# A change to a kernel

A Trainium2 kernel in Tile. Each change is traced through the code before it is run; then its result is given, and at the end why.

## The inputs

From the reference program:

~~~python
D_MODEL = 2048
BATCH = 1
SEQ = 256
DEPTH = 1
HEAD_DIM = 128
N_HEADS_DSA = 8
N_HEADS_MOBA = 8
KV_LATENT = 256
IDX_HEADS = 16
IDX_DIM = 64
DSA_TOPK_MAX = 256
MOBA_BLOCK = 256
MOBA_TOPK_MAX = 3
N_MEM = 256
N_HEADS_MEM = 4
D_FF = -(-8 * D_MODEL // (3 * 256)) * 256
ATTN_Q_BLOCK = 128
MOBA_Q_BLOCK = 64
DSA_WIDTH = N_HEADS_DSA * HEAD_DIM
MOBA_WIDTH = N_HEADS_MOBA * HEAD_DIM
MEM_WIDTH = N_HEADS_MEM * HEAD_DIM
SPLIT_SIZES = (DSA_WIDTH, KV_LATENT, IDX_HEADS * IDX_DIM, IDX_DIM, IDX_HEADS,
               MOBA_WIDTH, MOBA_WIDTH, MOBA_WIDTH, D_MODEL, D_MODEL)
IN_WIDTH = sum(SPLIT_SIZES)
ALPHA = (2.0 * DEPTH) ** 0.25
BETA = (8.0 * DEPTH) ** -0.25
LN_EPS = 1e-5
kernel_name = 'hybrid_dsa_moba_gated_deepnorm'
_drawn_inputs = setup_inputs
def setup_inputs(seed: int = 0) -> dict:
    key = jax.random.key(seed)
    ks = jax.random.split(key, 20)
    f32 = jnp.float32
    def nrm(k, shape, scale):
        return jax.random.normal(k, shape, f32) * scale
    v_off = sum(SPLIT_SIZES[:7])
    col_scale = jnp.ones((IN_WIDTH,), f32).at[v_off:v_off + MOBA_WIDTH].set(BETA)
    kv_scale = jnp.ones((2 * MEM_WIDTH,), f32).at[MEM_WIDTH:].set(BETA)
    return {
        'x': nrm(ks[0], (BATCH, SEQ, D_MODEL), 1.0),
        'mem': nrm(ks[1], (BATCH, N_MEM, D_MODEL), 1.0),
        'w_in': nrm(ks[2], (DEPTH, D_MODEL, IN_WIDTH), D_MODEL ** -0.5) * col_scale,
        'b_gate': nrm(ks[3], (DEPTH, 2, D_MODEL), 0.02),
        'kv_norm_g': 1.0 + nrm(ks[4], (DEPTH, KV_LATENT), 0.02),
        'idx_k_norm_g': 1.0 + nrm(ks[5], (DEPTH, IDX_DIM), 0.02),
        'idx_k_norm_b': nrm(ks[6], (DEPTH, IDX_DIM), 0.02),
        'w_uk': nrm(ks[7], (DEPTH, N_HEADS_DSA, HEAD_DIM, KV_LATENT), HEAD_DIM ** -0.5),
        'w_uv': nrm(ks[8], (DEPTH, N_HEADS_DSA, KV_LATENT, HEAD_DIM), BETA * KV_LATENT ** -0.5),
        'w_o_dsa': nrm(ks[9], (DEPTH, DSA_WIDTH, D_MODEL), BETA * DSA_WIDTH ** -0.5),
        'w_o_moba': nrm(ks[10], (DEPTH, MOBA_WIDTH, D_MODEL), BETA * MOBA_WIDTH ** -0.5),
        'w_out': nrm(ks[11], (DEPTH, D_MODEL, D_MODEL), BETA * D_MODEL ** -0.5),
        'w_q_mem': nrm(ks[12], (DEPTH, D_MODEL, MEM_WIDTH), D_MODEL ** -0.5),
        'w_kv_mem': nrm(ks[13], (DEPTH, D_MODEL, 2 * MEM_WIDTH), D_MODEL ** -0.5) * kv_scale,
        'w_o_mem': nrm(ks[14], (DEPTH, MEM_WIDTH, D_MODEL), BETA * MEM_WIDTH ** -0.5),
        'w_ffn_in': nrm(ks[15], (DEPTH, D_MODEL, 2 * D_FF), BETA * D_MODEL ** -0.5),
        'w_ffn_out': nrm(ks[16], (DEPTH, D_FF, D_MODEL), BETA * D_FF ** -0.5),
        'ln_g': 1.0 + nrm(ks[17], (DEPTH, 3, D_MODEL), 0.02),
        'ln_b': nrm(ks[18], (DEPTH, 3, D_MODEL), 0.02),
    }
def setup_inputs(seed=0):
    import zlib
    import numpy as np
    out = dict(_drawn_inputs(seed))
    spreads = {}
    factors = {'b_gate': 8.0, 'kv_norm_g': 8.0, 'idx_k_norm_g': 8.0, 'idx_k_norm_b': 8.0}
    for name, (base, spread) in spreads.items():
        noise = np.random.default_rng([zlib.crc32(name.encode()), seed]).standard_normal(out[name].shape)
        drawn = base * np.exp(spread * noise) if base else spread * noise
        out[name] = __import__('jax').numpy.asarray(drawn.astype(out[name].dtype))
    for name, factor in factors.items():
        out[name] = (out[name] * factor).astype(out[name].dtype)
    return out
~~~

## The kernel

This version passes the check below. Parts that the changes do not touch are left out, as marked.

~~~python
from contextlib import ExitStack, nullcontext
import numpy as np
import concourse.bass as bass
import concourse.tile as tile
from concourse import mybir
from concourse._compat import with_exitstack
from concourse.masks import make_identity
F32 = mybir.dt.float32
F32R = mybir.dt.float32r
AF = mybir.ActivationFunctionType
ALU = mybir.AluOpType
AX = mybir.AxisListType
P = 128
S = 256
NT = S // P
D = 2048
ND = D // P
HD = 128
NH = 8
LAT = 256
IH = 16
IDIM = 64
TOPK = min(256, S // 4)
NMH = 4
DFF = 5632
C_QD, C_KV, C_QI = 0, 1024, 1280
C_KI, C_QM, C_KM, C_VM = 2304, 2384, 3408, 4432
C_GA, C_GB = 5456, 7504
ALPHA = float(2.0 ** 0.25)
EPS = 1e-5
SCALE = float(HD ** -0.5)
BIG = 1e30
TAKEN = -3e38
KC = 2
NTURN = 2
W = 512
class Side:
    def __init__(self):
        self.queue = []
    def add(self, gen):
        self.queue.append(gen)
    def step(self, n=1):
        while n > 0 and self.queue:
            try:
                next(self.queue[0])
                n -= 1
            except StopIteration:
                self.queue.pop(0)
    def finish(self):
        while self.queue:
            self.step(1)
@with_exitstack
def trunk(ctx: ExitStack, tc: tile.TileContext, a, out: bass.AP):
    nc = tc.nc
    const = ctx.enter_context(tc.tile_pool(name="const", bufs=1))
    big = ctx.enter_context(tc.tile_pool(name="big", bufs=14))
    stream = ctx.enter_context(tc.tile_pool(name="stream", bufs=3))
    work = ctx.enter_context(tc.tile_pool(name="work", bufs=2))
    acc = ctx.enter_context(tc.tile_pool(name="acc", bufs=4, space=bass.MemoryType.PSUM))
    aux = ctx.enter_context(tc.tile_pool(name="aux", bufs=4, space=bass.MemoryType.PSUM))
    dram = ctx.enter_context(tc.tile_pool(name="dram", bufs=6, space=bass.MemoryType.DRAM))
    side = Side()
    last = [None]
    lows = []
    later = []
    def flush():
        for g in list(later):
            try:
                next(g)
            except StopIteration:
                later.remove(g)
    count = [0]
    def nm(s):
        count[0] += 1
        return f"{s}_{count[0]}"
    def b8(dtype=F32R):
        return big.tile([P, D], dtype, tag="b8", name=nm("b8"))
    def ps_aux(dtype=F32):
        return aux.tile([P, W], dtype, tag="aux", name=nm("aux"))
    def ps_acc():
        return acc.tile([P, W], F32, tag="acc", name=nm("acc"))
    def stage(dtype=F32):
        return work.tile([P, W], dtype, tag="stage", name=nm("stage"), bufs=4)
    def f(ap):
        return ap.bitcast(F32)
    class Quad:
        def __init__(self, k=4, t=256):
            self.t = b8()
            self.mixed = False
            self.hi = self.t[:, :1024].rearrange("p (k t) -> p k t", k=k)
            self.lo = self.t[:, 1024:].rearrange("p (k t) -> p k t", k=k)
    def split(hi, lo, src, eng=None):
        nc.scalar.activation(hi, src, AF.Copy)
        return (eng or nc.vector).tensor_tensor(lo, src, f(hi), op=ALU.subtract)
    def behind():
        return tc.issue_after(lows[-1].ins) if lows else nullcontext()
    ident = const.tile([P, P], F32, name="ident")
    make_identity(nc, ident)
    identr = const.tile([P, P], F32R, name="identr")
    nc.vector.tensor_copy(identr, ident)
    mhalf = const.tile([P, 1], F32, name="mhalf")
    nc.gpsimd.memset(mhalf, -0.5)
    dist, dsel = [], []
    for tt in range(NT):
        k = P * (tt + 1)
        di = const.tile([P, k], F32, name=f"dist{tt}")
        nc.gpsimd.iota(di, pattern=[[-1, k]], base=tt * P, channel_multiplier=1,
                       allow_small_or_imprecise_dtypes=True)
        nc.gpsimd.affine_select(out=di, in_=di, pattern=[[-1, k]], compare_op=ALU.is_ge, fill=BIG,
                                base=tt * P, channel_multiplier=1)
        dist.append(di)
        dsel.append(const.tile([P, k], F32, name=f"dsel{tt}"))
    def row_of(src, n, name):
        t = const.tile([P, n], F32, name=name)
        nc.sync.dma_start(t, src.partition_broadcast(P))
        return t
    def bias_chunk(src):
        t = work.tile([P, W], F32, tag="bias", name=nm("bias"), bufs=3)
        nc.sync.dma_start(t, src.partition_broadcast(P))
        return t
    def rstd(dst, var, scale):
        nc.gpsimd.tensor_scalar(dst, var, scale, EPS, op0=ALU.mult, op1=ALU.add)
        nc.gpsimd.tensor_tensor(dst, dst, mhalf, op=ALU.pow)
    def to_quad(q, tt, src):
        p = ps_aux()
        for i in range(4):
            nc.tensor.transpose(p[:, i * P:(i + 1) * P], src[:, i * P:(i + 1) * P], ident)
        sl = slice(tt * P, (tt + 1) * P)
        pv = p.rearrange("p (k t) -> p k t", k=4)
        split(q.hi[:, :, sl], q.lo[:, :, sl], pv)
    def later_quad(q, tt, src):
        to_quad(q, tt, src)
        yield
    def turn(q, src, mixed=True):
        q.mixed = mixed
        yield from turned(q.hi, q.lo, src, mixed)
    def turned(hi, lo, src, mixed):
        n = src.shape[0]
        t = work.tile([P, S // 32, P], F32, tag="turn", name=nm("turn"), bufs=NTURN)[:, :n // 32]
        for i in range(4):
            nc.sync.dma_start(t[32 * i:32 * i + 32], src[:, i * P:(i + 1) * P].rearrange("(t i) c -> i t c", i=32))
        yield
        tr = work.tile([P, 4, S], F32, tag="tr", name=nm("tr"))[:, :, :n]
        v = t.rearrange("p t (j k) -> p k t j", k=4) if mixed else t.rearrange("p t (k j) -> p k t j", k=4)
        with behind():
            for i in range(4):
                nc.vector.transpose(tr[:, i, :], v[:, i])
        nc.scalar.activation(hi, tr, AF.Copy)
        yield
        nc.vector.tensor_tensor(lo, tr, f(hi), op=ALU.subtract)
    def spill():
        return dram.tile([S, W], F32, tag="spill", name=nm("spill"))
    def keep(d, tt, src):
        nc.sync.dma_start(d[tt * P:(tt + 1) * P, :], src)
    def chunk_in(pieces, c, n, held=False, mixed=False, fine=None, eng=None):
        raw = stream.tile([P, KC, W], F32, tag="raw", name=nm("raw"), bufs=5)
        at = 0
        for w in pieces:
            m = w.shape[1]
            if mixed:
                g = c * KC // 4
                rows = w[g * W:(g + 1) * W, :].rearrange("(p k) n -> p k n", k=4)[:, c * KC % 4:c * KC % 4 + KC, :]
            else:
                rows = w[c * KC * P:(c + 1) * KC * P, :].rearrange("(k p) n -> p k n", p=P)
            for k in ([slice(i, i + 1) for i in range(KC)] if fine else [slice(0, KC)]):
                last[0] = nc.sync.dma_start(raw[:, k, at:at + m], rows[:, k, :])
                if fine:
                    next(fine, None)
            at += m
        t = b8() if held else stream.tile([P, D], F32R, tag="hl", name=nm("hl"), bufs=4)
        hi, lo = [t[:, i * KC * W:(i + 1) * KC * W].rearrange("p (k n) -> p k n", k=KC) for i in range(2)]
        for k in ([slice(i, i + 1) for i in range(KC)] if fine else [slice(0, KC)]):
            ins = split(hi[:, k, :n], lo[:, k, :n], raw[:, k, :n], eng)
            if eng is None:
                lows.append(ins)
        return hi, lo
    def chunk_mm(o, act, tt, c, kts, n, w):
        hi, lo = w
        sl = slice(tt * P, (tt + 1) * P)
        for kk in range(KC):
            k = c * KC + kk
            q = act[k // 4]
            xh, xl = q.hi[:, k % 4, sl], q.lo[:, k % 4, sl]
            nc.tensor.matmul(o[:, :n], xh, hi[:, kk, :n], start=k == 0, stop=False)
            nc.tensor.matmul(o[:, :n], xh, lo[:, kk, :n], start=False, stop=False)
            nc.tensor.matmul(o[:, :n], xl, hi[:, kk, :n], start=False, stop=k == kts - 1)
    def product(act, pieces, steps=1, before=None, first=None, seq=0, stream_seq=0, done=None):
        n = sum(w.shape[1] for w in pieces)
        kts = pieces[0].shape[0] // P
        nchunk = kts // KC
        out = [ps_acc() for _ in range(NT)]
        for c in range(nchunk - seq):
            w = chunk_in(pieces, c, n, mixed=act[c * KC // 4].mixed, fine=first if c == 0 else None)
            if first is not None and c == 0:
                for _ in first:
                    pass
            if before is not None:
                before(c)
            for tt in range(NT):
                chunk_mm(out[tt], act, tt, c, kts, n, w)
            flush()
            side.step(steps)
        if seq:
            ws = []
            for i, c in enumerate(range(nchunk - seq, nchunk)):
                ws.append(chunk_in(pieces, c, n, held=i >= stream_seq, mixed=act[c * KC // 4].mixed))
                chunk_mm(out[0], act, 0, c, kts, n, ws[-1])
                side.step(steps)
            done(0, out[0])
            for i, c in enumerate(range(nchunk - seq, nchunk)):
                chunk_mm(out[1], act, 1, c, kts, n, ws[i])
                side.step(steps)
            done(1, out[1])
        elif done is not None:
            for tt in range(NT):
                done(tt, out[tt])
        return out
    def mm3(o, lh, ll, rh, rl, start, stop):
        nc.tensor.matmul(o, lh, rh, start=start, stop=False)
        nc.tensor.matmul(o, lh, rl, start=False, stop=False)
        nc.tensor.matmul(o, ll, rh, start=False, stop=stop)
# ... lines 222 to 224 left out
    raw0 = stream.tile([P, NT, W], F32, tag="raw", name=nm("raw"), bufs=5)
# ... lines 226 to 241 left out
    def latent_weights():
        raw = b8(F32)
        rows = a["w_uk"][0].rearrange("h d c -> (h d) c")
# ... lines 245 to 253 left out
        for cc in range(2):
            q = b8()
            tr = work.tile([P, 4, S], F32, tag="tr", name=nm("tr")).rearrange("p k t -> p (k t)")
# ... lines 257 to 272 left out
    def wide(wsrc, load, tail=2):
        out = [[ps_acc() for _ in range(NT)] for _ in range(2)]
        def mm(g, c, hi, lo):
            x_ = xT[c // 4]
            for tt in range(NT):
                sl = slice(tt * P, (tt + 1) * P)
                mm3(out[g][tt], x_.hi[:, c % 4, sl], x_.lo[:, c % 4, sl], hi[:, g * W:(g + 1) * W],
                    lo[:, g * W:(g + 1) * W], c == 0, c == ND - 1)
        held = []
        for c in range(ND):
            raw = stream.tile([P, 2 * W], F32, tag="raw", name=nm("raw"), bufs=5)
            t = stream.tile([P, D], F32R, tag="hl", name=nm("hl"), bufs=4)
# ... lines 285 to 301 left out
        for g in range(2):
            for h in held:
                mm(g, *h)
            yield out[g]
    qi = []
    for ps in wide(w_in[:, C_QI:C_KI], load_x):
        t = b8().rearrange("p (h t) -> p h t", h=8)
        for tt in range(NT):
            sl = slice(tt * P, (tt + 1) * P)
            qs = work.tile([P, 8, 2, IDIM], F32R, tag="tr", name=nm("tr"))
            pv = ps[tt].rearrange("p (h d) -> p h d", h=8)
            split(qs[:, :, 0, :], qs[:, :, 1, :], pv)
            for i in range(2):
                p = ps_aux(F32R)
# ... lines 316 to 318 left out
                pt = f(p).rearrange("p (h t) -> p h t", h=4)
                nc.scalar.activation(t[:, i * 4:i * 4 + 4, sl], pt, AF.Copy)
        qi.append(t)
    side.add(latent_weights())
    kvg = row_of(a["kv_norm_g"][0], LAT, "kvg")
    kig = row_of(a["idx_k_norm_g"][0], IDIM, "kig")
    kib = row_of(a["idx_k_norm_b"][0], IDIM, "kib")
    widx = const.tile([P, NT, IH], F32, name="widx")
    ckv = [stage()[:, :LAT] for _ in range(NT)]
    ckT = const.tile([P, 2, 2, S], F32R, name="ckT")
    kiA = const.tile([P, S], F32R, name="kiA")
    kiB = const.tile([P, S], F32R, name="kiB")
    ps = product(xT, [w_in[:, C_KV:C_QI], w_in[:, C_KI:C_QM]])
    for tt in range(NT):
        sl = slice(tt * P, (tt + 1) * P)
        p = ps[tt]
        junk = stage()
        ssq = work.tile([P, 1], F32, tag="ssq", name=nm("ssq"))
        nc.scalar.activation(junk[:, :LAT], p[:, :LAT], AF.Square, accum_out=ssq)
        r = work.tile([P, 1], F32, tag="rst", name=nm("rst"))
        rstd(r, ssq, 1.0 / LAT)
        nc.vector.scalar_tensor_tensor(ckv[tt], p[:, :LAT], r, kvg, op0=ALU.mult, op1=ALU.mult)
        st = work.tile([P, 6], F32, tag="st1", name=nm("st1"))
        mv = work.tile([P, 2], F32, tag="mv1", name=nm("mv1"))
        nc.vector.bn_stats(st, p[:, LAT:LAT + IDIM])
        nc.vector.bn_aggr(mv, st)
        r2 = work.tile([P, 1], F32, tag="rst2", name=nm("rst2"))
        rstd(r2, mv[:, 1:2], 1.0)
        kn = work.tile([P, IDIM], F32, tag="kn", name=nm("kn"))
        nc.vector.tensor_scalar(kn, p[:, LAT:LAT + IDIM], mv[:, 0:1], r2, op0=ALU.subtract, op1=ALU.mult)
        nc.vector.tensor_tensor(kn, kn, kig, op=ALU.mult)
        nc.vector.tensor_tensor(kn, kn, kib, op=ALU.add)
        nc.scalar.activation(widx[:, tt, :], p[:, LAT + IDIM:LAT + IDIM + IH], AF.Copy, scale=float(IH ** -0.5))
        ks = work.tile([P, 2, 2, IDIM], F32R, tag="ks", name=nm("ks"), bufs=1)
        nc.vector.tensor_copy(ks[:, 0, 0, :], kn)
        nc.vector.tensor_tensor(ks[:, 0, 1, :], kn, f(ks[:, 0, 0, :]), op=ALU.subtract)
        nc.vector.tensor_copy(ks[:, 1, 1, :], f(ks[:, 0, 0, :]))
        nc.vector.tensor_copy(ks[:, 1, 0, :], f(ks[:, 0, 1, :]))
        pk = ps_aux(F32R)
        for i in range(2):
            nc.tensor.transpose(pk[:, i * P:(i + 1) * P], ks[:, i, :, :].rearrange("p a b -> p (a b)"), identr)
        nc.vector.tensor_copy(kiA[:, sl], f(pk[:, 0:P]))
        nc.vector.tensor_copy(kiB[:, sl], f(pk[:, P:2 * P]))
        pc = ps_aux()
        for cc in range(2):
            nc.tensor.transpose(pc[:, cc * P:(cc + 1) * P], ckv[tt].rearrange("p (c k) -> p k c", k=2)[:, cc], ident)
        split(ckT[:, 0, :, sl], ckT[:, 1, :, sl], pc[:, :2 * P].rearrange("p (c t) -> p c t", c=2))
    khT, vh = [], []
    def latent_heads():
        for g in range(2):
            q = Quad()
            for i in range(2):
                p = ps_aux()
# ... lines 372 to 398 left out
        for tt in range(NT):
# ... lines 400 to 410 left out
    def attention(q, kT, v, bias, slopes, oT, causal):
        width = 384 if causal else 512
        PT = [b8()[:, :4 * width].rearrange("p (h t) -> p h t", h=4) for _ in range(2)]
        ss = []
        for tt in range(NT):
# ... lines 416 to 418 left out
            s = work.tile([P, 4, S], F32, tag="s", name=nm("s"))[:, :, :nk]
            mx = work.tile([P, 4], F32, tag="mx", name=nm("mx"), bufs=4)
            sm = work.tile([P, 4], F32, tag="sm", name=nm("sm"), bufs=4)
# ... lines 422 to 437 left out
        for s, mx, sm, nk in ss:
# ... lines 439 to 441 left out
        for s, mx, sm, nk in ss:
# ... lines 443 to 470 left out
        for tt, (s, mx, sm, nk) in enumerate([] if causal else ss):
# ... lines 472 to 499 left out
        for kt in range(NT):
            while len(v) <= kt:
                yield
            ts = slice(kt * S, (kt + 1) * S)
            for h in range(4):
                hs = slice(h * HD, (h + 1) * HD)
                mm3(ps[h][:, :S], v[kt].hi[:, kt, hs], v[kt].lo[:, kt, hs], PT[0][:, h, ts], PT[1][:, h, ts],
                    kt == 0, kt == 1)
            yield
        for h in range(4):
            split(oT.hi[:, h, :], oT.lo[:, h, :], ps[h][:, :S])
    SLOPES = [2.0 ** (-8.0 * (i + 1) / NH) for i in range(NH)]
    qd = [None, None]
    oTa = [None, None]
    def dsa():
        for tt in range(NT):
            nk = P * (tt + 1)
            per = W // nk
            sl = slice(tt * P, (tt + 1) * P)
            sc = work.tile([P, S], F32, tag="score", name=nm("score"), bufs=1)[:, :nk]
            for b in range(IH // per):
                p = ps_aux()
                for j in range(per):
                    h = b * per + j
                    lhsT = qi[h // 8][:, h % 8, sl]
                    o = p[:, j * nk:(j + 1) * nk]
                    nc.tensor.matmul(o, lhsT, kiA[:, :nk], start=True, stop=False)
                    nc.tensor.matmul(o, lhsT, kiB[:, :nk], start=False, stop=True)
                r = stage()
                nc.scalar.activation(r, p, AF.Relu, scale=float(IDIM ** -0.5))
                for j in range(per):
                    h = b * per + j
                    w = widx[:, tt, h:h + 1]
                    rj = r[:, j * nk:(j + 1) * nk]
                    if h == 0:
                        nc.vector.tensor_scalar(sc, rj, w, None, op0=ALU.mult)
                    else:
                        nc.vector.scalar_tensor_tensor(sc, rj, w, sc, op0=ALU.mult, op1=ALU.add)
                yield
            nc.gpsimd.affine_select(out=sc, in_=sc, pattern=[[-1, nk]], compare_op=ALU.is_ge, fill=-BIG,
                                    base=tt * P, channel_multiplier=1)
            m8 = work.tile([P, 8], F32, tag="m8", name=nm("m8"))
# ... lines 542 to 557 left out
        bias = bias_chunk(a["b_gate"][0][0, j * W:(j + 1) * W])
        ps = product(xT, [w_in[:, C_GA + j * W:C_GA + (j + 1) * W]], 2)
        for tt in range(NT):
            nc.vector.tensor_tensor(ma[tt][:, j * W:(j + 1) * W], ps[tt], bias, op=ALU.add)
    oTb = [None, None]
    def moba(g, q, k, v):
        oTb[g] = Quad()
        yield from attention(q, k, [v], dist, SLOPES[4 * g:4 * g + 4], oTb[g], True)
    def values(act, col, wsrc, steps=1):
        ps = product(act, [wsrc[:, col:col + W]], steps)
        q = Quad(k=2)
        for tt in range(NT):
            split(q.hi[:, tt, :], q.lo[:, tt, :], ps[tt])
        return q
# ... lines 572 to 580 left out
    for tt in range(NT):
        nc.scalar.activation(ma[tt], ma[tt], AF.Sigmoid)
    for j in range(4):
        cs = slice(j * W, (j + 1) * W)
        ps = product(oTa, [a["w_o_dsa"][0][:, cs]], 2)
        for tt in range(NT):
# ... lines 587 to 589 left out
        cs = slice(j * W, (j + 1) * W)
        bias = bias_chunk(a["b_gate"][0][1, cs])
        pg = product(xT, [w_in[:, C_GB + j * W:C_GB + (j + 1) * W]], 2)
        gb = []
        for tt in range(NT):
# ... lines 595 to 603 left out
        for tt in range(NT):
# ... lines 605 to 609 left out
        q.mixed = True
        mT.append(q)
    tok = []
    def load_row(dst, src):
        for i in range(2):
            cs = slice(i * D // 2, (i + 1) * D // 2)
            with tc.issue_after(last[0].ins):
                nc.sync.dma_start(dst[:, cs], src[:, cs])
            yield
            yield
    def load_tok():
        for tt in range(NT):
            tok.append(b8(F32))
            yield from load_row(tok[tt], x[tt * P:(tt + 1) * P, :])
    class Norm:
        def __init__(self, i):
            self.i = i
            self.rows = []
            self.stats = [work.tile([P, 4, 6], F32, tag="lnst", name=nm("lnst")) for _ in range(NT)]
            self.quads = None
        def load(self):
            for src in (a["ln_g"], a["ln_b"]):
                self.rows.append(b8(F32))
                yield from load_row(self.rows[-1], src[0][self.i].partition_broadcast(P))
        def add(self, tt, j, p):
            cs = slice(j * W, (j + 1) * W)
            nc.vector.scalar_tensor_tensor(tok[tt][:, cs], tok[tt][:, cs], ALPHA, p, op0=ALU.mult, op1=ALU.add)
            nc.vector.bn_stats(self.stats[tt][:, j, :], tok[tt][:, cs])
        def scales(self, tt):
            mv = work.tile([P, 2], F32, tag="lnmv", name=nm("lnmv"))
            nc.vector.bn_aggr(mv, self.stats[tt])
            r = work.tile([P, 1], F32, tag="lnr", name=nm("lnr"))
            rstd(r, mv[:, 1:2], 1.0)
            return mv[:, 0:1], r
        def blocks(self, todo, sc):
            prev = None
            def op(tt, j, scalar, row, op0, op1):
                nonlocal prev
                t = tok[tt][:, j * W:(j + 1) * W]
                with tc.issue_after(prev.ins) if prev is not None else nullcontext():
                    prev = nc.vector.scalar_tensor_tensor(t, t, scalar, self.rows[row][:, j * W:(j + 1) * W],
                                                          op0=op0, op1=op1)
            for i in range(len(todo) + 2):
                if i >= 2:
                    tt, j = todo[i - 2]
                    op(tt, j, sc[tt][1], 1, ALU.mult, ALU.add)
                if i < len(todo):
                    tt, j = todo[i]
                    op(tt, j, sc[tt][0], 0, ALU.subtract, ALU.mult)
                if i >= 2:
                    yield todo[i - 2]
        def run(self, tts, lag):
            if self.quads is None:
                self.quads = [Quad() for _ in range(4)]
            sc = {tt: self.scales(tt) for tt in tts}
            done = []
            for tt, j in self.blocks([(tt, j) for j in range(4) for tt in tts], sc):
                done.append((tt, j))
                if len(done) > lag:
                    tt, j = done[-1 - lag]
                    to_quad(self.quads[j], tt, tok[tt][:, j * W:(j + 1) * W])
                yield
            for tt, j in done[-lag:]:
                to_quad(self.quads[j], tt, tok[tt][:, j * W:(j + 1) * W])
                yield
        def finish(self, tt):
            sc = {tt: self.scales(tt)}
            for tt, j in self.blocks([(tt, j) for j in range(4)], sc):
                cs = slice(j * W, (j + 1) * W)
                nc.sync.dma_start(out[0, tt * P:(tt + 1) * P, cs], tok[tt][:, cs])
    mem_quads = []
    def load_mem():
        for j in range(4):
            q = Quad()
            with tc.issue_after(last[0].ins):
                g = turn(q, mem[:, j * W:(j + 1) * W])
                next(g)
            mem_quads.append(q)
            yield
            for _ in g:
                yield
            yield
    n1 = Norm(0)
    side.add(load_tok())
    side.add(n1.load())
    for j in range(4):
        cs = slice(j * W, (j + 1) * W)
        ps = product(mT, [a["w_out"][0][:, cs]])
        for tt in range(NT):
            n1.add(tt, j, ps[tt])
# ... lines 700 to 715 left out
    def add_values(tt, p):
        split(vc.hi[:, tt, :], vc.lo[:, tt, :], p)
        vcs.append(vc)
    product(mem_quads, [w_kv[:, NMH * HD:]], 2, seq=2, stream_seq=2, done=add_values)
    wo = a["w_o_mem"][0]
    ws = {}
    def wo_chunk(j, c):
        if (j, c) not in ws:
            ws[j, c] = chunk_in([wo[:, j * W:(j + 1) * W]], c, W, held=True)
        return ws[j, c]
    for i in range(2):
        wo_chunk(i // 2, i % 2)
    side.finish()
    for tt in range(NT):
        for j in range(4):
            p = ps_acc()
            kts = NMH * HD // P
            for c in range(kts // KC):
                chunk_mm(p, [oTc], tt, c, kts, W, wo_chunk(j, c))
            n2.add(tt, j, p)
            side.step(2)
        side.finish()
        side.add(n2.run([tt], 4))
        side.step(1)
    x2T = n2.quads
    FAST = (0, 1)
    ORDER = (0, 2, 3, 1, 4, 5, 6, 7)
    def fast_acts():
        q = Quad()
        for t, c in enumerate(FAST):
            st = stage()
            a11, a12 = [tok[0][:, (2 * c + i) * P:(2 * c + i + 1) * P] for i in range(2)]
            a21, a22 = [tok[1][:, (2 * c + i) * P:(2 * c + i + 1) * P] for i in range(2)]
            s1, s2, s3, s4 = [st[:, i * P:(i + 1) * P] for i in range(4)]
            nc.vector.tensor_tensor(s1, a21, a22, op=ALU.add)
            nc.vector.tensor_tensor(s2, s1, a11, op=ALU.subtract)
            nc.vector.tensor_tensor(s3, a11, a21, op=ALU.subtract)
            nc.vector.tensor_tensor(s4, a12, s2, op=ALU.subtract)
            to_quad(q, t, st)
        return q
    class Banks:
        def __init__(self, last_cell):
            self.t, self.begun = {}, set()
            self.last_cell = last_cell
        def mm(self, name, x, w, stop=False):
            if name not in self.t:
                self.t[name] = ps_acc() if name[0] == "x" else ps_aux()
            (xh, xl), (wh, wl) = x, w
            mm3(self.t[name], xh, xl, wh, wl, name not in self.begun, stop)
            self.begun.add(name)
    def load_chunk(w, c, mixed=False):
        raw = stream.tile([P, KC, W], F32, tag="raw", name=nm("raw"), bufs=5)
        last[0] = nc.sync.dma_start(raw, w[c * KC * P:(c + 1) * KC * P, :].rearrange("(k p) n -> p k n", p=P))
        return raw
    def hl_tile():
        t = stream.tile([P, D], F32R, tag="hl", name=nm("hl"), bufs=4)
        return [t[:, i * KC * W:(i + 1) * KC * W].rearrange("p (k n) -> p k n", k=KC) for i in range(2)]
    def act_of(q, k, tt):
        sl = slice(tt * P, (tt + 1) * P)
        return q.hi[:, k, sl], q.lo[:, k, sl]
    def fast_cell(bk, act, sq, t, c, ws, stop):
        q, k = act[c * KC // 4], c * KC % 4
        a11, a12, a22 = act_of(q, k, 0), act_of(q, k + 1, 0), act_of(q, k + 1, 1)
        s1, s2, s3, s4 = [act_of(sq, i, t) for i in range(4)]
        r0, r1 = [load_chunk(w, c) for w in ws]
        ha, la = hl_tile()
        lows.append(split(ha, la, r0))
        hb, lb = hl_tile()
        tb = work.tile([P, 2, W], F32, tag="tw", name=nm("tw"), bufs=1)
        nc.vector.tensor_tensor(tb[:, 0], r1[:, 0], r0[:, 0], op=ALU.subtract)
        nc.vector.tensor_tensor(tb[:, 1], r1[:, 1], r1[:, 0], op=ALU.subtract)
        hc, lc = hl_tile()
        tcs = work.tile([P, 2, W], F32, tag="s", name=nm("s"))
        nc.vector.tensor_tensor(tcs[:, 0], r1[:, 1], tb[:, 0], op=ALU.subtract)
        nc.vector.tensor_tensor(tcs[:, 1], r0[:, 1], tcs[:, 0], op=ALU.subtract)
        b22 = work.tile([P, 2, W], F32R, tag="s", name=nm("s"))
        split(b22[:, 0], b22[:, 1], r1[:, 1])
        split(hb, lb, tb)
        lows.append(split(hc, lc, tcs))
        bk.mm("m1", a11, (ha[:, 0], la[:, 0]), stop)
        bk.mm("m5", s1, (hb[:, 0], lb[:, 0]), stop)
        bk.mm("m7", s3, (hb[:, 1], lb[:, 1]), stop)
        bk.mm("m6", s2, (hc[:, 0], lc[:, 0]), stop)
        bk.mm("x11", a12, (ha[:, 1], la[:, 1]))
        bk.mm("x12", s4, (b22[:, 0], b22[:, 1]))
        bk.mm("x21", a22, (hc[:, 1], lc[:, 1]))
    def plain_cell(bk, act, c, ws, stop):
        q, k = act[c * KC // 4], c * KC % 4
        for n, w in enumerate(ws):
            raw = load_chunk(w, c)
            hi, lo = hl_tile()
            lows.append(split(hi, lo, raw))
            for tt in range(NT):
                for kk in range(KC):
                    bk.mm(f"x{tt + 1}{n + 1}", act_of(q, k + kk, tt), (hi[:, kk], lo[:, kk]), stop and kk == KC - 1)
            flush()
            side.step(1)
    def sums(bk):
        m = bk.t
        c11, c12, c21, c22 = [stage() for _ in range(4)]
        nc.scalar.activation(c11, m["m1"], AF.Copy)
        nc.vector.tensor_tensor(c12, c11, m["m6"], op=ALU.add)
        nc.vector.tensor_tensor(c21, c12, m["m7"], op=ALU.add)
        nc.vector.tensor_tensor(c12, c12, m["m5"], op=ALU.add)
        nc.vector.tensor_tensor(c22, c21, m["m5"], op=ALU.add)
        return c11, c12, c21, c22
    hT = []
    wf = a["w_ffn_in"][0]
    sq = None
    for j in range(DFF // W):
        gs = []
        def gate(tt, p):
            g = stage()
            nc.scalar.activation(g, p, AF.Silu)
            gs.append(g)
        q = Quad()
        d = spill()
        if j == 0:
            product(x2T, [wf[:, j * W:(j + 1) * W]], seq=8, stream_seq=3, done=gate)
            side.finish()
            sq = fast_acts()
            pu = product(x2T, [wf[:, DFF + j * W:DFF + (j + 1) * W]])
            for tt in range(NT):
                nc.vector.tensor_tensor(gs[tt], gs[tt], pu[tt], op=ALU.mult)
                keep(d, tt, gs[tt])
        else:
            ws = [wf[:, j * W:(j + 1) * W], wf[:, DFF + j * W:DFF + (j + 1) * W]]
            bk = Banks(None)
            for i, c in enumerate(ORDER):
                if c in FAST:
                    fast_cell(bk, x2T, sq, FAST.index(c), c, ws, c == FAST[-1])
                    flush()
                    side.step(1)
                    if c == FAST[-1]:
                        cs = sums(bk)
                else:
                    plain_cell(bk, x2T, c, ws, i == len(ORDER) - 1)
            for tt in range(NT):
                g, u = cs[2 * tt:2 * tt + 2]
                nc.vector.tensor_tensor(g, g, bk.t[f"x{tt + 1}1"], op=ALU.add)
                nc.scalar.activation(g, g, AF.Silu)
                nc.vector.tensor_tensor(u, u, bk.t[f"x{tt + 1}2"], op=ALU.add)
                nc.vector.tensor_tensor(g, g, u, op=ALU.mult)
                keep(d, tt, g)
        later.append(turn(q, d))
        q.mixed = True
        hT.append(q)
    n3 = Norm(2)
    side.add(n3.load())
    for j in range(4):
        def finish(tt, p):
            n3.add(tt, j, p)
            if j == 3:
                n3.finish(tt)
        product(hT, [a["w_ffn_out"][0][:, j * W:(j + 1) * W]], seq=8 if j == 3 else 0, stream_seq=3, done=finish)
_INS = ["x", "mem", "w_in", "b_gate", "kv_norm_g", "idx_k_norm_g", "idx_k_norm_b", "w_uk", "w_uv", "w_o_dsa",
        "w_o_moba", "w_out", "w_q_mem", "w_kv_mem", "w_o_mem", "w_ffn_in", "w_ffn_out", "ln_g", "ln_b"]
def program(shapes):
    import concourse.bacc as bacc
    nc = bacc.Bacc("TRN2", target_bir_lowering=False, num_devices=1, dynamic_dma_scratch_size=2048)
    a = {n: nc.dram_tensor(f"in_{n}", s, F32, kind="ExternalInput").ap() for n, s in shapes.items()}
    out = nc.dram_tensor("out_0", (1, S, D), F32, kind="ExternalOutput").ap()
    with tile.TileContext(nc, schedule_with_timeline_sim=True) as tc:
        trunk(tc, a, out)
    return nc
def kernel(**inputs):
    from concourse.bass_utils import run_bass_kernel_spmd
    arrays = {n: np.ascontiguousarray(inputs[n]) for n in _INS}
    nc = program({n: v.shape for n, v in arrays.items()})
    r = run_bass_kernel_spmd(nc, [{f"in_{n}": v for n, v in arrays.items()}], core_ids=[0])
    return r.results[0]["out_0"]
~~~

## The check

Each version is built for the chip and then run in the instruction-level simulator with its race detector on. The run must end, and the outputs must be finite and agree with the reference within bounds. A version can fail by a data race, a semaphore race, a deadlock, NaN or inf, wrong values, a read of memory that it has not written, or a refusal by the build. The simulator fills memory that was never written with NaN and refuses most reads of bytes that still belong to an earlier tile. Tile gives a tile its slot at its first write; tiles of one tag take their slots in the order in which the code first writes them, while other ready work may be reordered; a deadlock over slots is found when the kernel is built.

## Change 1, to the kernel above

~~~diff
--- before.py
+++ after.py
@@ -56,6 +56,8 @@
     big = ctx.enter_context(tc.tile_pool(name="big", bufs=14))
     stream = ctx.enter_context(tc.tile_pool(name="stream", bufs=3))
     work = ctx.enter_context(tc.tile_pool(name="work", bufs=2))
+    early = ExitStack()
+    attn = early.enter_context(tc.tile_pool(name="attn", bufs=1))
     acc = ctx.enter_context(tc.tile_pool(name="acc", bufs=4, space=bass.MemoryType.PSUM))
     aux = ctx.enter_context(tc.tile_pool(name="aux", bufs=4, space=bass.MemoryType.PSUM))
     dram = ctx.enter_context(tc.tile_pool(name="dram", bufs=6, space=bass.MemoryType.DRAM))
@@ -84,8 +86,8 @@
     def f(ap):
         return ap.bitcast(F32)
     class Quad:
-        def __init__(self, k=4, t=256):
-            self.t = b8()
+        def __init__(self, k=4, t=256, tile=None):
+            self.t = b8() if tile is None else tile
             self.mixed = False
             self.hi = self.t[:, :1024].rearrange("p (k t) -> p k t", k=k)
             self.lo = self.t[:, 1024:].rearrange("p (k t) -> p k t", k=k)
@@ -103,19 +105,19 @@
     dist, dsel = [], []
     for tt in range(NT):
         k = P * (tt + 1)
-        di = const.tile([P, k], F32, name=f"dist{tt}")
+        di = attn.tile([P, k], F32, name=f"dist{tt}")
         nc.gpsimd.iota(di, pattern=[[-1, k]], base=tt * P, channel_multiplier=1,
                        allow_small_or_imprecise_dtypes=True)
         nc.gpsimd.affine_select(out=di, in_=di, pattern=[[-1, k]], compare_op=ALU.is_ge, fill=BIG,
                                 base=tt * P, channel_multiplier=1)
         dist.append(di)
-        dsel.append(const.tile([P, k], F32, name=f"dsel{tt}"))
+        dsel.append(attn.tile([P, k], F32, name=f"dsel{tt}"))
     def row_of(src, n, name):
-        t = const.tile([P, n], F32, name=name)
+        t = attn.tile([P, n], F32, name=name)
         nc.sync.dma_start(t, src.partition_broadcast(P))
         return t
     def bias_chunk(src):
-        t = work.tile([P, W], F32, tag="bias", name=nm("bias"), bufs=3)
+        t = attn.tile([P, W], F32, tag="bias", name=nm("bias"), bufs=3)
         nc.sync.dma_start(t, src.partition_broadcast(P))
         return t
     def rstd(dst, var, scale):
@@ -131,10 +133,10 @@
     def later_quad(q, tt, src):
         to_quad(q, tt, src)
         yield
-    def turn(q, src, mixed=True):
+    def turn(q, src, mixed=True, sq=None):
         q.mixed = mixed
-        yield from turned(q.hi, q.lo, src, mixed)
-    def turned(hi, lo, src, mixed):
+        yield from turned(q.hi, q.lo, src, mixed, sq)
+    def turned(hi, lo, src, mixed, sq=None):
         n = src.shape[0]
         t = work.tile([P, S // 32, P], F32, tag="turn", name=nm("turn"), bufs=NTURN)[:, :n // 32]
         for i in range(4):
@@ -148,6 +150,21 @@
         nc.scalar.activation(hi, tr, AF.Copy)
         yield
         nc.vector.tensor_tensor(lo, tr, f(hi), op=ALU.subtract)
+        if sq is not None:
+            yield
+            (a11, a12), (a21, a22) = [[tr[:, i::2, tt * P:(tt + 1) * P] for i in range(2)] for tt in range(NT)]
+            t = work.tile([P, 4, 2, P], F32, tag="tw", name=nm("tw"), bufs=1)
+            with behind():
+                block_sums([t[:, i] for i in range(4)], a11, a12, a21, a22)
+            t = t.rearrange("p i c t -> p i (c t)")
+            nc.scalar.activation(sq.hi, t, AF.Copy)
+            yield
+            nc.vector.tensor_tensor(sq.lo, t, f(sq.hi), op=ALU.subtract)
+    def block_sums(s, a11, a12, a21, a22):
+        nc.vector.tensor_tensor(s[0], a21, a22, op=ALU.add)
+        nc.vector.tensor_tensor(s[1], s[0], a11, op=ALU.subtract)
+        nc.vector.tensor_tensor(s[2], a11, a21, op=ALU.subtract)
+        nc.vector.tensor_tensor(s[3], a12, s[1], op=ALU.subtract)
     def spill():
         return dram.tile([S, W], F32, tag="spill", name=nm("spill"))
     def keep(d, tt, src):
@@ -323,11 +340,11 @@
     kvg = row_of(a["kv_norm_g"][0], LAT, "kvg")
     kig = row_of(a["idx_k_norm_g"][0], IDIM, "kig")
     kib = row_of(a["idx_k_norm_b"][0], IDIM, "kib")
-    widx = const.tile([P, NT, IH], F32, name="widx")
+    widx = attn.tile([P, NT, IH], F32, name="widx")
     ckv = [stage()[:, :LAT] for _ in range(NT)]
-    ckT = const.tile([P, 2, 2, S], F32R, name="ckT")
-    kiA = const.tile([P, S], F32R, name="kiA")
-    kiB = const.tile([P, S], F32R, name="kiB")
+    ckT = attn.tile([P, 2, 2, S], F32R, name="ckT")
+    kiA = attn.tile([P, S], F32R, name="kiA")
+    kiB = attn.tile([P, S], F32R, name="kiB")
     ps = product(xT, [w_in[:, C_KV:C_QI], w_in[:, C_KI:C_QM]])
     for tt in range(NT):
         sl = slice(tt * P, (tt + 1) * P)
@@ -349,7 +366,7 @@
         nc.vector.tensor_tensor(kn, kn, kig, op=ALU.mult)
         nc.vector.tensor_tensor(kn, kn, kib, op=ALU.add)
         nc.scalar.activation(widx[:, tt, :], p[:, LAT + IDIM:LAT + IDIM + IH], AF.Copy, scale=float(IH ** -0.5))
-        ks = work.tile([P, 2, 2, IDIM], F32R, tag="ks", name=nm("ks"), bufs=1)
+        ks = attn.tile([P, 2, 2, IDIM], F32R, tag="ks", name=nm("ks"), bufs=1)
         nc.vector.tensor_copy(ks[:, 0, 0, :], kn)
         nc.vector.tensor_tensor(ks[:, 0, 1, :], kn, f(ks[:, 0, 0, :]), op=ALU.subtract)
         nc.vector.tensor_copy(ks[:, 1, 1, :], f(ks[:, 0, 0, :]))
@@ -516,7 +533,7 @@
             nk = P * (tt + 1)
             per = W // nk
             sl = slice(tt * P, (tt + 1) * P)
-            sc = work.tile([P, S], F32, tag="score", name=nm("score"), bufs=1)[:, :nk]
+            sc = attn.tile([P, S], F32, tag="score", name=nm("score"), bufs=1)[:, :nk]
             for b in range(IH // per):
                 p = ps_aux()
                 for j in range(per):
@@ -635,13 +652,17 @@
             cs = slice(j * W, (j + 1) * W)
             nc.vector.scalar_tensor_tensor(tok[tt][:, cs], tok[tt][:, cs], ALPHA, p, op0=ALU.mult, op1=ALU.add)
             nc.vector.bn_stats(self.stats[tt][:, j, :], tok[tt][:, cs])
+        def add_to(self, tt, j, p):
+            cs = slice(j * W, (j + 1) * W)
+            nc.vector.tensor_tensor(tok[tt][:, cs], tok[tt][:, cs], p, op=ALU.add)
+            nc.vector.bn_stats(self.stats[tt][:, j, :], tok[tt][:, cs])
         def scales(self, tt):
             mv = work.tile([P, 2], F32, tag="lnmv", name=nm("lnmv"))
             nc.vector.bn_aggr(mv, self.stats[tt])
             r = work.tile([P, 1], F32, tag="lnr", name=nm("lnr"))
             rstd(r, mv[:, 1:2], 1.0)
             return mv[:, 0:1], r
-        def blocks(self, todo, sc):
+        def blocks(self, todo, sc, ahead=2):
             prev = None
             def op(tt, j, scalar, row, op0, op1):
                 nonlocal prev
@@ -649,15 +670,15 @@
                 with tc.issue_after(prev.ins) if prev is not None else nullcontext():
                     prev = nc.vector.scalar_tensor_tensor(t, t, scalar, self.rows[row][:, j * W:(j + 1) * W],
                                                           op0=op0, op1=op1)
-            for i in range(len(todo) + 2):
-                if i >= 2:
-                    tt, j = todo[i - 2]
+            for i in range(len(todo) + ahead):
+                if i >= ahead:
+                    tt, j = todo[i - ahead]
                     op(tt, j, sc[tt][1], 1, ALU.mult, ALU.add)
                 if i < len(todo):
                     tt, j = todo[i]
                     op(tt, j, sc[tt][0], 0, ALU.subtract, ALU.mult)
-                if i >= 2:
-                    yield todo[i - 2]
+                if i >= ahead:
+                    yield todo[i - ahead]
         def run(self, tts, lag):
             if self.quads is None:
                 self.quads = [Quad() for _ in range(4)]
@@ -674,7 +695,7 @@
                 yield
         def finish(self, tt):
             sc = {tt: self.scales(tt)}
-            for tt, j in self.blocks([(tt, j) for j in range(4)], sc):
+            for tt, j in self.blocks([(tt, j) for j in range(4)], sc, 3):
                 cs = slice(j * W, (j + 1) * W)
                 nc.sync.dma_start(out[0, tt * P:(tt + 1) * P, cs], tok[tt][:, cs])
     mem_quads = []
@@ -738,6 +759,8 @@
         side.add(n2.run([tt], 4))
         side.step(1)
     x2T = n2.quads
+    early.close()
+    ffn = ctx.enter_context(tc.tile_pool(name="ffn", bufs=1))
     FAST = (0, 1)
     ORDER = (0, 2, 3, 1, 4, 5, 6, 7)
     def fast_acts():
@@ -746,11 +769,7 @@
             st = stage()
             a11, a12 = [tok[0][:, (2 * c + i) * P:(2 * c + i + 1) * P] for i in range(2)]
             a21, a22 = [tok[1][:, (2 * c + i) * P:(2 * c + i + 1) * P] for i in range(2)]
-            s1, s2, s3, s4 = [st[:, i * P:(i + 1) * P] for i in range(4)]
-            nc.vector.tensor_tensor(s1, a21, a22, op=ALU.add)
-            nc.vector.tensor_tensor(s2, s1, a11, op=ALU.subtract)
-            nc.vector.tensor_tensor(s3, a11, a21, op=ALU.subtract)
-            nc.vector.tensor_tensor(s4, a12, s2, op=ALU.subtract)
+            block_sums([st[:, i * P:(i + 1) * P] for i in range(4)], a11, a12, a21, a22)
             to_quad(q, t, st)
         return q
     class Banks:
@@ -765,7 +784,11 @@
             self.begun.add(name)
     def load_chunk(w, c, mixed=False):
         raw = stream.tile([P, KC, W], F32, tag="raw", name=nm("raw"), bufs=5)
-        last[0] = nc.sync.dma_start(raw, w[c * KC * P:(c + 1) * KC * P, :].rearrange("(k p) n -> p k n", p=P))
+        rows = w[c * KC * P:(c + 1) * KC * P, :].rearrange("(k p) n -> p k n", p=P)
+        if mixed:
+            g = c * KC // 4
+            rows = w[g * W:(g + 1) * W, :].rearrange("(p k) n -> p k n", k=4)[:, c * KC % 4:c * KC % 4 + KC, :]
+        last[0] = nc.sync.dma_start(raw, rows)
         return raw
     def hl_tile():
         t = stream.tile([P, D], F32R, tag="hl", name=nm("hl"), bufs=4)
@@ -777,7 +800,7 @@
         q, k = act[c * KC // 4], c * KC % 4
         a11, a12, a22 = act_of(q, k, 0), act_of(q, k + 1, 0), act_of(q, k + 1, 1)
         s1, s2, s3, s4 = [act_of(sq, i, t) for i in range(4)]
-        r0, r1 = [load_chunk(w, c) for w in ws]
+        r0, r1 = [load_chunk(w, c, q.mixed) for w in ws]
         ha, la = hl_tile()
         lows.append(split(ha, la, r0))
         hb, lb = hl_tile()
@@ -802,7 +825,7 @@
     def plain_cell(bk, act, c, ws, stop):
         q, k = act[c * KC // 4], c * KC % 4
         for n, w in enumerate(ws):
-            raw = load_chunk(w, c)
+            raw = load_chunk(w, c, q.mixed)
             hi, lo = hl_tile()
             lows.append(split(hi, lo, raw))
             for tt in range(NT):
@@ -820,6 +843,8 @@
         nc.vector.tensor_tensor(c22, c21, m["m5"], op=ALU.add)
         return c11, c12, c21, c22
     hT = []
+    FAST_H = (8, 9, 10)
+    sqs = {}
     wf = a["w_ffn_in"][0]
     sq = None
     for j in range(DFF // W):
@@ -857,17 +882,72 @@
                 nc.vector.tensor_tensor(u, u, bk.t[f"x{tt + 1}2"], op=ALU.add)
                 nc.vector.tensor_tensor(g, g, u, op=ALU.mult)
                 keep(d, tt, g)
-        later.append(turn(q, d))
+        if j in FAST_H:
+            t = None if j == FAST_H[0] else ffn.tile([P, D], F32R, tag="sq", name=nm("sq"), bufs=len(FAST_H) - 1)
+            sqs[j] = Quad(tile=t)
+        later.append(turn(q, d, sq=sqs.get(j)))
         q.mixed = True
         hT.append(q)
     n3 = Norm(2)
-    side.add(n3.load())
-    for j in range(4):
-        def finish(tt, p):
-            n3.add(tt, j, p)
-            if j == 3:
+    HELD = 4
+    nh = len(hT) * 2
+    fast_c = [2 * j + i for j in FAST_H for i in range(2)]
+    slow_c = [c for c in range(nh) if c not in fast_c]
+    plans = []
+    for lead in (5, 0):
+        rest, plan = list(slow_c[lead:]), list(slow_c[:lead])
+        for c in fast_c:
+            plan += [c] + rest[:2]
+            rest = rest[2:]
+        plans.append(plan + rest)
+    for g, plan in enumerate(plans):
+        wo = a["w_ffn_out"][0]
+        ws = [wo[:, (2 * g + n) * W:(2 * g + n + 1) * W] for n in range(2)]
+        bk = Banks(None)
+        held = plan[-HELD:] if g else []
+        if g:
+            side.add(n3.load())
+        for i, c in enumerate(plan):
+            if c in held:
+                break
+            if c in fast_c:
+                fast_cell(bk, hT, sqs[c // 2], c % 2, c, ws, c == fast_c[-1])
+                flush()
+                side.step(1)
+            else:
+                plain_cell(bk, hT, c, ws, i == len(plan) - 1)
+            if c == fast_c[-1]:
+                for k, t in enumerate(sums(bk)):
+                    tt, n = k // 2, 2 * g + k % 2
+                    o = tok[tt][:, n * W:(n + 1) * W]
+                    nc.vector.scalar_tensor_tensor(o, o, ALPHA, t, op0=ALU.mult, op1=ALU.add)
+        chunks = []
+        for c in held:
+            for n in range(2):
+                raw = load_chunk(ws[n], c, True)
+                if len(chunks) < 3:
+                    hi, lo = hl_tile()
+                else:
+                    t = b8()
+                    hi, lo = [t[:, i * KC * W:(i + 1) * KC * W].rearrange("p (k n) -> p k n", k=KC) for i in range(2)]
+                lows.append(split(hi, lo, raw))
+                chunks.append((c, n, hi, lo))
+        for tt in range(NT):
+            for c, n, hi, lo in (sorted(chunks, key=lambda x: x[1]) if tt else chunks):
+                q, k = hT[c // 2], c * KC % 4
+                for kk in range(KC):
+                    bk.mm(f"x{tt + 1}{n + 1}", act_of(q, k + kk, tt), (hi[:, kk], lo[:, kk]),
+                          c == held[-1] and kk == KC - 1)
+                side.step(1)
+                if tt and c == held[-1]:
+                    n3.add_to(tt, 2 * g + n, bk.t[f"x{tt + 1}{n + 1}"])
+            for n in range(2):
+                if not (tt and held):
+                    n3.add_to(tt, 2 * g + n, bk.t[f"x{tt + 1}{n + 1}"])
+            if held:
+                if tt == 0:
+                    side.finish()
                 n3.finish(tt)
-        product(hT, [a["w_ffn_out"][0][:, j * W:(j + 1) * W]], seq=8 if j == 3 else 0, stream_seq=3, done=finish)
 _INS = ["x", "mem", "w_in", "b_gate", "kv_norm_g", "idx_k_norm_g", "idx_k_norm_b", "w_uk", "w_uv", "w_o_dsa",
         "w_o_moba", "w_out", "w_q_mem", "w_kv_mem", "w_o_mem", "w_ffn_in", "w_ffn_out", "ln_g", "ln_b"]
 def program(shapes):
~~~

### Trace

1. The hunks in order.
 - A new SBUF pool `attn` is opened under `early`.
 - `Quad` accepts a given tile.
 - `dist`, `dsel`, the rows, `bias`, `widx`, `ckT`, `kiA`, `kiB`, `ks` and `score` move to `attn`.
 - `turn` and `turned` take `sq`; with it they add one tile of tag `tw` (`bufs=1`), `block_sums` and two writes into `sq`.
 - `Norm` gains `add_to`, and `blocks` gains `ahead`.
 - `early.close()` runs, then pool `ffn` opens.
 - `load_chunk` honours `mixed`.
 - `FAST_H = (8, 9, 10)` gets act-sum quads: the first from `b8`, the other two from `ffn`.
 - The output product becomes two passes of `Banks` with `plans` and `held` chunks.

2. Pool space. Bytes per partition in `attn`:
 - `dist` 512+1024 and `dsel` 1536 make 3072.
 - The rows 1024+256+256 bring 4608.
 - `bias` 3*2048 brings 10752.
 - `widx` 128 brings 10880.
 - `ckT` 4096 brings 14976.
 - `kiA` and `kiB` bring 17024.
 - `ks` and `score` bring 19072.

 `ffn` holds two [P, 2048] fp32r tiles, 16384 bytes, which is less than what `early.close()` gives back. `attn` is the last SBUF pool opened before the close, since `acc` and `aux` are PSUM and `dram` is DRAM. The printed users of its tiles all come before `x2T = n2.quads`, and `side` then holds at most `n2.run`, which touches `tok`, rows and quads only.

3. Indices of the act sums. `tr[:, i::2, tt * P:(tt + 1) * P]` has shape [P, 2, P]: chunk index, then token. For `c % 2 = 1` it selects k = 2 and 3, which is what `act_of(q, k, ..)` takes with `k = c * KC % 4 = 2`. The [P, 4, 2, P] tile is viewed as [P, 4, 256], so `act_of(sq, i, t)` with `t = c % 2` reads columns t*128 onward of sum i. These agree, and `sq.hi` is [P, 4, 256] as well. The operands are SBUF tensors on DVE and ACT, all starting at partition 0.

4. Weights in `mixed` order. `load_chunk` with `mixed` uses the same `(p k) n -> p k n`, k=4 expression as `chunk_in`. For x2T quads `mixed` stays False, and every hT quad gets `q.mixed = True`. The rows match.

5. Plans. `nh` = 22, `fast_c` = 16..21 and `slow_c` = 0..15.
 - Plan 0 is 0..4, 16, 5, 6, 17, 7, 8, 18, 9, 10, 19, 11, 12, 20, 13, 14, 21, 15.
 - Plan 1 is 16, 0, 1, 17, 2, 3, 18, 4, 5, 19, 6, 7, 20, 8, 9, 21, 10, 11, then held 12..15.

 Each chunk appears once. The m banks stop at 21; the x banks stop at 15 in both passes. The four x banks fill `acc`, and the four m banks fill `aux`.

6. Is ALPHA applied once? `sums` is followed by `scalar_tensor_tensor(o, o, ALPHA, t)` for each (tt, n) at c = 21, and `add_to` then adds the x bank. With `held` empty (g = 0) both n are added at each tt. With g = 1, tt = 0 goes through the `for n` loop and tt = 1 through `c == held[-1]`. Each block is added exactly once before `finish`.

7. Flush counting for hT[8]. `later.append(turn(q, d, sq=...))` for j = 8 is stepped during j = 9, whose ORDER is 0, 2, 3, 1, 4...
 - After the cell of c = 0: flush 1, the DMA loads.
 - In c = 2: flush 2 gives the transposes and `hi`, flush 3 gives `lo`.
 - In c = 3: flush 4 gives `tw`, `block_sums` and `activation(sq.hi, ...)`; flush 5 gives `sq.lo`.
 - Then `fast_cell` for c = 1 writes its `tb`, also tag `tw`.

 In code order the `tw` tile of `turned` is complete before `tb`. What remains is whether its release can actually occur there, since `sq.hi` must obtain a slot first.

8. Big slots at that time, 14 in all. Live until their last accessor:
 - `tok`: 2, used to the end.
 - `x2T`: 4, read in every j to 10.
 - - `sq` of `fast_acts`: 1, read at c = 0 and 1 in every j from 1 to 10.
 - hT[0..6]: 7, read in the output passes.

 2+4+1+7 = 14. The earlier users, such as the held chunks of j = 0 and the rows of `n2`, are finished. hT[7], first written during j = 8, has no slot. How did the base version survive this? hT[7] and hT[8] wait in the two `tr` slots and hT[9], hT[10] in the two `turn` slots; the cells of j = 8..10 use neither tag, so they finish and x2T is released. Four hT tiles then enter, making 13. The base's two rows and five held chunks fit because hT[0..6] are released during the final product. The count is consistent with a passing base.

9. The same wait with the new code. `sqs[8] = Quad(tile=None)` calls `b8()`, because `j == FAST_H[0]` gives `t = None`. Its first write, `nc.scalar.activation(sq.hi, t, AF.Copy)`, comes behind hT[7] and hT[8] in tag `b8`. The earliest `b8` releases are x2T[1] after c = 3 of j = 10, and x2T[0] with `sq` after c = 1 of j = 10. Until then `sq.hi` cannot be written.

10. What is held meanwhile? The `tw` tile is read by `activation(sq.hi, t)` and by `tensor_tensor(sq.lo, t, f(sq.hi))`, so it stays live until `sqs[8]` has a slot. `block_sums` itself reads only `tr` and can run early. The tag has `bufs=1` and is first written in code order, so the `tb` of j = 9, c = 1 comes after it:
`tb = work.tile([P, 2, W], F32, tag="tw", name=nm("tw"), bufs=1)`.
Can `tb` go first? No, code order within the tag forbids it. If `block_sums` had not yet run, `tb` would wait just the same.

11. The cycle. `tb` (j = 9, c = 1) waits for the release of the `tw` tile; that waits for `sq.hi` of `sqs[8]`, which waits for x2T or the old `sq` to be released. Those need the matmuls of j = 10. The m5 and m7 matmuls of j = 9 need `hb` split from `tb`, and `sums` of j = 9 needs m5 and m7, so their aux banks stay occupied. The fast cell of j = 10, c = 0 then cannot obtain all of its m banks, and `sq` and x2T[0] stay live. Could x2T[1] alone be released by running plain cells of j = 10 early? Its x banks need `acc` slots still held by j = 9, whose final `add` reads need `cs` from `sums`. That path closes too, and even one slot would go to hT[7] before `sqs[8]`.

12. Remaining places. `ffn` quads for j = 9 and 10 need no `b8` slot, so only `sqs[8]` forms the loop. In the held part, three chunks use `hl` and five use `b8`; in plan 1 hT[0..5] are finished by then, so slots would exist for these and the rows.

13. Weighing. Indices, banks, weights and sums agree with the base. The slot cycle through `tw` (one buffer) and `b8` (14 full) depends on counts and code order rather than timing, so it should be met on every schedule, when the kernel is built. The forecast is a deadlock.

Verdict before the run: it deadlocks (chance of passing: 6 in 100).

### Result

The version deadlocked.

~~~text
DeadlockException: Deadlock detected!
Tile b8_1302_8465 (needed by I-8875, InstActivation from kernel.py::150) is waiting for a slot of tag 'b8' of pool 'big' (bufs=14); all of that tag's slots are held by b8_1022_6810, b8_1078_7141, b8_1134_7472, b8_1190_7803, b8_1246_8134, b8_689_4611, b8_699_4689, b8_901_6018, b8_902_6019, b8_903_6020, b8_904_6021, b8_917_6136, b8_943_6312, b8_966_6479.
Tile raw_1462_9371 (needed by I-9372, InstDMACopy from kernel.py::791) is waiting for a slot of tag 'raw' of pool 'stream' (bufs=5); all of that tag's slots are held by raw_1444_9268, raw_1445_9270, raw_1456_9320, raw_1458_9337, raw_1460_9354.
Tile tw_1448_9276 (needed by I-9277, InstTensorTensor from kernel.py::808) is waiting for a slot of tag 'tw' of pool 'work' (bufs=1); all of that tag's slots are held by tw_1441_9244.
If the tiles on a line above must be live at the same time, raise bufs= for their tag or give some of them another tag.
  line 964, in kernel: nc = program({n: v.shape for n, v in arrays.items()})
  line 958, in program: with tile.TileContext(nc, schedule_with_timeline_sim=True) as tc:
~~~

## Trying a fix

Step 11 found this: `b8_1302_8465` is hT[7], queued before `sqs[8]`; `tw_1441_9244` is the sum tile in `turned`, blocking `tw_1448_9276`, the `tb` at line 808. `FAST_H[0]` chose `b8` too early. Repair: `ffn` for 8 and 9, `b8` for 10, without another buffer.

~~~diff
--- before.py
+++ after.py
@@ -884,5 +884,5 @@
                 keep(d, tt, g)
         if j in FAST_H:
-            t = None if j == FAST_H[0] else ffn.tile([P, D], F32R, tag="sq", name=nm("sq"), bufs=len(FAST_H) - 1)
+            t = None if j == FAST_H[-1] else ffn.tile([P, D], F32R, tag="sq", name=nm("sq"), bufs=len(FAST_H) - 1)
             sqs[j] = Quad(tile=t)
         later.append(turn(q, d, sq=sqs.get(j)))
~~~

The j = 8 sum tile now drains into `ffn`. The j = 9 one needs a `tr` slot, freed once x2T[1] ends after c = 3 of j = 10 and hT[7] enters. `sqs[10]` comes last: 2 `tok`, 11 hT and itself make 14. Space is unchanged, and ten slots free up in plan 1 for two rows and five held chunks. Numerics or a left-out line could still hide a second fault. Chance of passing: 87 in 100.

The patched version passed the check.

The pass confirms that the cycle is gone and that the check meets no second fault; the patched version was not run on a chip. It does not prove the slot-by-slot order of the forecast. The patch cures the fault and gives up no fast chunk and no buffer. Another place to mend, which was not tried, is the tag of the sum tile in `turned`; an own tag in `ffn` would bring that pool to 20480 bytes, against the 19072 of `attn`.

## Why change 1 failed

The deciding rule is the check's: one tag's tiles are first written in the order in which the code writes them. In a tag with one buffer, a tile one of whose readers waits for a slot in another tag therefore holds back every later tile of its own tag.

Before the change `tw` had no user but `tb` in `fast_cell`. The turns waiting for `b8` held `tr` and `turn` slots, which the cells of j = 8..10 do not use, so those cells could finish and release x2T.

On a chip. The build stops while the instructions are being ordered, so no program exists and nothing reaches a chip.

The trace in hindsight. The forecast was right. Steps 8 to 11 decided it: the sum 2+4+1+7 = 14 and the wait of `tb` behind the single `tw` slot both hold. The trace did not foresee the `raw` line, which is likely a further consequence: r0, r1 and later chunks stay held.

Step 2 is false in one detail: `n2.run` "touches `tok`, rows and quads only". `scales` also reads `self.stats` and `mhalf` and writes `lnmv` and `lnr`, and `to_quad` takes an `aux` bank. None is an `attn` tile, so the closing of that step stands. Step 10 is loose in the same way: `block_sums` does not read only `tr`, since `s[1]` and `s[3]` read back `s[0]` and `s[1]` from the `tw` tile; that it can run early stands.

The other counts hold on recount: 19072 and 16384 bytes, both plans, five flushes. The first result bears out step 10: `tb` does not go ahead of the earlier `tw` tile. The pass of the patched version agrees with step 12, by which `ffn` quads close no loop and slots exist for the rows and the held chunks.

To carry over. When a deferred generator gains a tile in a small tag that the main loop also uses, check whether a reader of that tile must first obtain a slot in a full tag. If that slot is freed only by later loop work needing the same small tag, and the small tag has no other buffer to give, the build will deadlock.
